# A change to a kernel

A Trainium2 kernel in Tile. Each change is traced through the code before it is run; then its result is given, and at the end why.

## The inputs

From the reference program:

~~~python
D_MODEL = 2048
BATCH = 1
SEQ = 256
DEPTH = 1
HEAD_DIM = 128
N_MEM = 256
GRID_W = 64
DIL_PAIRS = ((128, 1), (512, 4), (2048, 16))
A_HEADS_PER_GROUP = 2
A_HEADS = A_HEADS_PER_GROUP * len(DIL_PAIRS)
A_BLOCK = 64
B_Q_HEADS = 6
B_KV_HEADS = 2
B_QBLOCK = 128
ROPE_THETA = 10000.0
C_HEADS = 4
N_BRANCH = 3
REL_BUCKETS = 32
REL_MAX_DIST = 1024
D_FF = -(-8 * D_MODEL // (3 * 256)) * 256
EPS = 1e-6
NEG = -1e30
A_W = A_HEADS * HEAD_DIM
A_OUT_W = A_HEADS_PER_GROUP * HEAD_DIM
B_QW = B_Q_HEADS * HEAD_DIM
B_KVW = B_KV_HEADS * HEAD_DIM
C_W = C_HEADS * HEAD_DIM
IN_SPLITS = (A_W, A_W, A_W, B_QW, B_KVW, B_KVW, C_W, N_BRANCH * D_MODEL)
IN_W = sum(IN_SPLITS)
NSA_HEADS = 16
NSA_KV_GROUPS = 4
HEADS_PER_GROUP = NSA_HEADS // NSA_KV_GROUPS
NSA_WIDTH = NSA_HEADS * HEAD_DIM
KV_WIDTH = NSA_KV_GROUPS * HEAD_DIM
CMP_LEN = 32
CMP_STRIDE = 16
SLC_LEN = 64
SLC_TOP_N = 16
SLC_LOCAL = 2
FORCE_BONUS = 1e4
WINDOW = 512
WIN_Q_BLOCK = 128
SLC_Q_BLOCK = 32
LRU_WIDTH = 2048
def setup_inputs(seed=0):
    out = dict(first_inputs(seed))
    for name, value in second_inputs(seed + 1).items():
        if name != "x":
            out[name + "_2"] = value
    return out
def setup_inputs(seed=0):
    import zlib
    import numpy as np
    out = dict(_drawn_inputs(seed))
    spreads = {}
    factors = {'g_mix': 6.054,
     'g_qa': 8.0,
     'g_ka': 8.0,
     'g_qb': 8.0,
     'g_kb': 8.0,
     'g_mem': 8.0,
     'g_qc': 8.0,
     'g_kc': 8.0,
     'ada_b_2': 3.202,
     'norm1_g_2': 8.0,
     'cmp_pos_k_2': 8.0,
     'cmp_w1_k_2': 5.49,
     'cmp_w2_k_2': 5.489,
     'cmp_pos_v_2': 45.026,
     'lru_conv_b_2': 8.0,
     'lru_wa_2': 3.602,
     'lru_ba_2': 52.824,
     'lru_bi_2': 25.143,
     'norm2_g_2': 8.0,
     'ffn_conv_b_2': 27.75,
     'final_g_2': 7.397,
     'g_ffn': 2.787}
    for name, (base, spread) in spreads.items():
        noise = np.random.default_rng([zlib.crc32(name.encode()), seed]).standard_normal(out[name].shape)
        drawn = base * np.exp(spread * noise) if base else spread * noise
        out[name] = jnp.asarray(drawn.astype(out[name].dtype))
    for name, factor in factors.items():
        out[name] = (out[name] * factor).astype(out[name].dtype)
    return out
~~~

## The kernel

This version passes the check below. Parts that the changes do not touch are left out, as marked.

~~~python
import math
from collections import deque
from contextlib import ExitStack
import numpy as np
import concourse.bass as bass
import concourse.tile as tile
from concourse import mybir
from concourse._compat import with_exitstack
F32 = mybir.dt.float32
F32R = mybir.dt.float32r
AF = mybir.ActivationFunctionType
OP = mybir.AluOpType
AX = mybir.AxisListType
# ... lines 14 to 18 left out
HD = 128
# ... lines 20 to 23 left out
SCALE = 1.0 / math.sqrt(HD)
_V = {}
_o = 0
for _n, _w in (("g_mix", 16), ("g_mem", 16), ("g_ffn", 16), ("n1", 16), ("n2", 16), ("cw", 64), ("cb", 16),
# ... lines 28 to 32 left out
_C = {}
# ... lines 34 to 37 left out
NC_ = _o
NC0 = _C["cos"][0]
@with_exitstack
def block_kernel(ctx: ExitStack, tc: tile.TileContext, a: dict, out: bass.AP):
    nc = tc.nc
    V, A, PE, G, S = nc.vector, nc.scalar, nc.tensor, nc.gpsimd, nc.sync
    cp = ctx.enter_context(tc.tile_pool(name="cp", bufs=1))
    wp = ctx.enter_context(tc.tile_pool(name="wp", bufs=3))
    u4 = ctx.enter_context(tc.tile_pool(name="u4", bufs=30))
    sp = ctx.enter_context(tc.tile_pool(name="sp", bufs=4))
    ps = ctx.enter_context(tc.tile_pool(name="ps", bufs=8, space=PSUM))
    dp = ctx.enter_context(tc.tile_pool(name="dp", bufs=1, space=DRAM))
    ctx.enter_context(tc.manual_schedule())
    def bank():
        return ps.tile([128, 512], F32, name="bank", tag="bank")
    def u(dt=F32):
        return u4.tile([128, 1024], dt, name="u", tag="u")
    def small(w, nm):
        return sp.tile([128, w], F32, name=nm, tag=nm)
    def half():
# ... lines 58 to 65 stand in the diff
    V.tensor_copy(ones2, onesf)
    sqrt_w = cp.tile([128, 1], F32, name="sqrt_w")
    def vc(n, i=None, w=1):
        lo, hi = _V[n]
        return vec[:, lo:hi] if i is None else vec[:, lo + i:lo + i + w]
    def cc(n):
        lo, hi = _C[n]
        return con[:, lo:hi]
    ident = cc("ident")
    items = []
    def plan(name, lo=0, hi=None):
        ap = a[name]
        for i in range(lo, ap.shape[0] if hi is None else hi):
            items.append(("w", ap[i], ap.shape[2]))
    HALF1 = ((0, 24), (24, 44))
    HALF2 = ((0, 24), (24, 48))
# ... lines 82 to 91 stand in the diff
    plan("w_o")
    def plan_ffn(up, down, nh, halves):
        for lo, hi in halves:
            for m in range(lo, hi):
                plan(up, m, m + 1)
                plan(up, nh + m, nh + m + 1)
            for n in range(4):
                for kg in range(lo // 4, hi // 4):
                    i = n * (nh // 4) + kg
                    plan(down, i, i + 1)
    plan_ffn("ffn1_up", "ffn1_dn", 44, HALF1)
    plan("w2_k")
    plan("w2_v")
    plan("w2_g")
    plan("w2_q")
    plan("w2_m", 0, 16)
    for m in range(16):
        plan("w2_m", 32 + m, 33 + m)
        plan("proj_a", m, m + 1)
    plan("w2_m", 16, 32)
    for m in range(16):
        plan("w2_m", 48 + m, 49 + m)
        plan("proj_b", m, m + 1)
    plan("w_out")
    plan_ffn("ffn2_up", "ffn2_dn", 48, HALF2)
    ada = deque((j, k) for j in (0, 1, 3, 4, 2, 5) for k in range(16))
    seq = []
    for i, it in enumerate(items):
        seq.append(it)
        if i >= 10 and ada and (96 - len(ada)) * 4.0 <= i - 10:
            seq.append(("a",) + ada.popleft())
    assert not ada
    RAW, HL = 3, 5
    raw_t, split_t = {}, {}
    side = deque()
    st = {"dma": 0, "split": 0, "use": 0}
    ada_acc = {}
    c_act = cp.tile([128, 16], F32, name="c_act")
    def emit_dma(i):
        it = seq[i]
        r = wp.tile([128, 2048], F32, name="raw", tag="raw", bufs=RAW)
        if it[0] == "w":
            S.dma_start(r[:, :it[2]], it[1])
        else:
            S.dma_start(r, a["ada_w"][it[1] * 16 + it[2]])
        raw_t[i] = r
    def emit_split(i):
        it = seq[i]
        r = raw_t.pop(i)
        if it[0] == "w":
            hl = []
            for o in range(0, it[2], 1024):
# ... lines 144 to 147 left out
                V.tensor_tensor(l[:, :w], r[:, o:o + w], h[:, :w].bitcast(F32), op=OP.subtract)
                hl.append((h, l))
            split_t[i] = hl
        else:
# ... lines 152 to 154 left out
            for q in range(2):
                src = r[:, q * 1024:(q + 1) * 1024]
                if k == 0:
                    V.tensor_scalar(ada_acc[j][q], src, c_act[:, k:k + 1], None, op0=OP.mult)
                else:
                    V.scalar_tensor_tensor(ada_acc[j][q], src, c_act[:, k:k + 1], ada_acc[j][q],
                                           op0=OP.mult, op1=OP.add)
            if k == 15:
                side.extendleft(reversed(ada_row(j)))
    def prefetch(upto):
        while st["dma"] < min(len(seq), upto):
            emit_dma(st["dma"])
            st["dma"] += 1
    def advance(upto):
        while st["split"] <= min(upto, len(seq) - 1):
            prefetch(st["split"] + 1)
# ... lines 171 to 187 stand in the diff
                f = side.popleft()
                if f is not None:
                    f()
    def drain():
        while side:
            pump()
    def late(f):
        side.extend([None, f])
    def skew(units, lags):
        slots = []
        for s in range(len(units) + lags[-1]):
            fs = [units[s - g][k] for k, g in reversed(list(enumerate(lags))) if 0 <= s - g < len(units)]
            slots.append(lambda fs=fs: [f() for f in fs])
        return slots
    def ch(lst, k):
        return lst[k // 4][:, (k % 4) * 256:(k % 4) * 256 + 256]
    class Act:
# ... lines 205 to 211 left out
        def hi(self, k, t0=0, w=256):
            return self._at(self.h, k, t0, w)
        def lo(self, k, t0=0, w=256):
            return self._at(self.l, k, t0, w)
    def split_chunk(x, k, src):
        A.copy(x.hi(k), src)
        V.tensor_tensor(x.lo(k), src, x.hi(k).bitcast(F32), op=OP.subtract)
    def mm3_d(acc, w, off, x, k0, ks, start=True, stop=True):
        for k in ks:
            o = off + k * 128
            wh, wl = w[o // 1024]
            o %= 1024
            PE.matmul(acc, wh[:, o:o + 128], x.hi(k0 + k), start=start and k == ks[0], stop=False)
            PE.matmul(acc, wh[:, o:o + 128], x.lo(k0 + k), start=False, stop=False)
            PE.matmul(acc, wl[:, o:o + 128], x.hi(k0 + k), start=False, stop=stop and k == ks[-1])
    def gemm_d(x):
        w = get()
# ... lines 229 to 238 stand in the diff
    def gemm_t(x, nk, evac):
        accs = [bank(), bank()]
        for kg in range(nk // 4):
            wt = get()
            for t in range(2):
                for kc in range(4):
                    k = kg * 4 + kc
                    wh, wl = wt[kc // 2]
                    w = slice((kc % 2) * 512, (kc % 2) * 512 + 512)
                    PE.matmul(accs[t], x.hi(k, t * 128, 128), wh[:, w], start=k == 0, stop=False)
                    PE.matmul(accs[t], x.lo(k, t * 128, 128), wh[:, w], start=False, stop=False)
                    PE.matmul(accs[t], x.hi(k, t * 128, 128), wl[:, w], start=False, stop=k == nk - 1)
                if kg == nk // 4 - 1:
                    evac(t, accs[t])
            pump()
    def rstd_of(ssq, n, w):
        v = small(16, "rs_v")[:, :w]
        y = small(16, "rs_y")[:, :w]
        z = small(16, "rs_z")[:, :w]
        V.tensor_scalar(v, ssq, 1.0 / n, EPS, op0=OP.mult, op1=OP.add)
        V.reciprocal(y, v)
        A.activation(y, y, AF.Sqrt)
        V.tensor_tensor(z, y, y, op=OP.mult)
        V.tensor_tensor(z, z, v, op=OP.mult)
        V.tensor_scalar(z, z, -0.5, 1.5, op0=OP.mult, op1=OP.add)
        r = small(16, "rs_r")[:, :w]
        V.tensor_tensor(r, y, z, op=OP.mult)
        return r
# ... lines 267 to 270 left out
    def square(p, n, t, x):
        sq = sp.tile([128, 512], F32, name="sq", tag="w512", bufs=2)
        A.activation(sq, part(x, n, t), AF.Square, accum_out=p[:, 4 * t + n:4 * t + n + 1])
    def row_rstd(p):
        s = small(2, "ssq2")
        V.tensor_reduce(s, p.rearrange("p (t n) -> p t n", t=2), axis=AX.X, op=OP.add)
        return rstd_of(s, D, 2)
    def bcast_T(r, rb):
        b = bank()
        for t in range(2):
            dg = sp.tile([128, 128], F32, name="dg", tag="dg", bufs=1)
            V.tensor_scalar(dg, ident, r[:, t:t + 1], None, op0=OP.mult)
            PE.matmul(b[:, t * 128:t * 128 + 128], onesf, dg, start=True, stop=True)
        V.tensor_copy(rb, b[:, :256])
    def rows_T(x, k):
        b = bank()
        for c in range(2):
            for t in range(2):
                o = ((k + c) % 8) * 128
                PE.transpose(b[:, c * 256 + t * 128:c * 256 + t * 128 + 128], x[t][(k + c) // 8][:, o:o + 128], ident)
# ... lines 291 to 301 stand in the diff
            src = b[:, c * 256:c * 256 + 256]
            g = gain[:, k + c:k + c + 1]
            if c == 0:
                V.tensor_scalar(ch(ft, k + c), src, g, None, op0=OP.mult)
            else:
                A.activation(ch(ft, k + c), src, AF.Identity, scale=g)
    def scale_shift(xt, ft, k, rb, shift):
        f = ch(ft, k)
        s = shift[:, k:k + 1]
        (G if k % 3 == 2 else V).tensor_tensor(f, f, rb, op=OP.mult)
        A.activation(xt.hi(k), f, AF.Identity, bias=s)
        V.scalar_tensor_tensor(xt.lo(k), f, s, xt.hi(k).bitcast(F32), op0=OP.add, op1=OP.subtract)
    def load_rows(src):
        x = [[u(), u()], [u(), u()]]
        for hf in range(2):
            for t in range(2):
                S.dma_start(x[t][hf], src[t * 128:(t + 1) * 128, hf * 1024:(hf + 1) * 1024])
# ... lines 319 to 321 left out
    def ada_row(j):
        d = []
        def split():
            for q in range(2):
# ... lines 326 to 328 left out
                V.tensor_tensor(l, acc, h.bitcast(F32), op=OP.subtract)
                d.append((h, l))
        def total():
            for q in range(2):
# ... lines 333 to 335 left out
                for n in range(2):
                    b = bank()
# ... lines 338 to 340 left out
                    V.tensor_tensor(r[0:1, s], r[0:1, s], b[0:1, :], op=OP.add)
                cols[j] = grow[j:j + 1, :]
                G.dma_start(grow[j:j + 1, q * 1024:(q + 1) * 1024], r[0:1, :])
        return [split, None, total]
    def load_cols(j):
        r = cp.tile([128, 16], F32, name=f"mod{j}")
        G.dma_start(r, bass.AP(tensor=cols[j].tensor, offset=cols[j].offset, ap=[[1, 128], [128, 16]]))
        return r
    def load_bcast(src):
        r = [u(), u()]
        for q in range(2):
            S.dma_start(r[q], bass.AP(tensor=src.tensor, offset=src.offset + q * 1024, ap=[[0, 128], [1, 1024]]))
        return r
    def modulation(js, jc, gain):
        sh, sc = load_cols(js), load_cols(jc)
        V.scalar_tensor_tensor(sc, sc, 1.0, gain, op0=OP.add, op1=OP.mult)
        return sh, sc
    mem = load_rows(a["mem"])
    prefetch(RAW)
    xin = load_rows(a["x"])
    memT, xT = Act(), Act()
    for k in range(0, 16, 2):
        gain_T(mem, memT, k, vc("g_mem"))
    p_mem, p_x = small(8, "ssq8"), small(8, "ssq8")
    advance(0)
    for n in range(4):
        for t in range(2):
            square(p_mem, n, t, mem)
    r_mem = cp.tile([128, 2], F32, name="r_mem")
    r_x = cp.tile([128, 2], F32, name="r_x")
# ... lines 371 to 379 stand in the diff
    gsc = cp.tile([128, 2], F32, name="gsc")
    def make_rope():
        A.activation(c_act, vc("c"), AF.Silu)
        V.tensor_scalar(gsc[:, 0:1], vc("gqa"), SCALE, None, op0=OP.mult)
        V.tensor_scalar(gsc[:, 1:2], vc("gqc"), SCALE, None, op0=OP.mult)
        cs, r = u(), u()
        G.dma_start(cs[:, :512], a["con"][:, NC0:NC0 + 512])
        for i, nm in enumerate(("qb", "kb")):
            src = a["g_" + nm]
            g = cs[:, 512 + i * 128:640 + i * 128]
            G.dma_start(g, bass.AP(tensor=src.tensor, offset=src.offset, ap=[[0, 128], [1, 128]]))
            c_ = r[:, i * 512:i * 512 + 256].rearrange("p (t d) -> p t d", t=2)
            s_ = r[:, i * 512 + 256:i * 512 + 512].rearrange("p (t d) -> p t d", t=2)
            for t in range(2):
                co = cs[:, t * 128:(t + 1) * 128]
                sn = cs[:, 256 + t * 128:256 + (t + 1) * 128]
                V.tensor_tensor(c_[:, t, :], co, g, op=OP.mult)
                V.tensor_tensor(s_[:, t, 0:128:2], sn[:, 0:128:2], g[:, 1:128:2], op=OP.mult)
                V.tensor_tensor(s_[:, t, 1:128:2], sn[:, 1:128:2], g[:, 0:128:2], op=OP.mult)
            rope[nm] = (c_, s_)
    btile = []
    def bias1():
# ... lines 402 to 405 left out
        G.dma_start(tab, a["rel_bias"])
        G.dma_start(hot[:32, :512], a["hot"])
        G.dma_start(hot[:6, 512:1024], a["dil"])
        G.dma_start(bs[:, 512:640], a["con"][:, _C["rev"][0]:_C["rev"][1]])
        fws = []
        def go():
            bb = bank()
            PE.matmul(bb[:6, :], tab, hot[:32, :512], start=True, stop=True)
            V.tensor_tensor(bs[:6, :512], bb[:6, :], hot[:6, 512:1024], op=OP.add)
            G.dma_start(scr, bs[:6, :512])
            for i in range(3):
                fw = u()
                fws.append(fw)
                for q in range(2):
                    G.dma_start(fw[:, q * 384:q * 384 + 384],
                                bass.AP(tensor=scr.tensor, offset=scr.offset + (2 * i + q) * 512,
                                        ap=[[1, 128], [1, 384]]))
        def flip(i):
            bt = u()
            btile.append(bt)
            for q in range(2):
                b = bank()
                PE.matmul(b[:, :384], bs[:, 512:640], fws[i][:, q * 384:q * 384 + 384], start=True, stop=True)
                V.tensor_copy(bt[:, q * 384:q * 384 + 384], b[:, :384])
        side.extend([go, None, None, None] + [lambda i=i: flip(i) for i in range(3)])
    stores = {}
    VN = {"va": 6, "vb": 2, "vc": 4}
# ... lines 433 to 442 left out
    def proj_heads(x, r, cols):
        t4 = None if all(kd in VN for kd, _ in cols) else u()
        def evac(t, acc):
            if t4 is None:
                for i, (kd, h) in enumerate(cols):
                    A.activation(tmj(kd, VN[kd], t, h), acc[:, i * 128:i * 128 + 128], AF.Identity,
                                 scale=r[:, t:t + 1])
                return
            A.activation(t4[:, t * 512:t * 512 + 512], acc, AF.Identity, scale=r[:, t:t + 1])
            if t == 1:
                after()
        def after():
            w = [i for i, (kd, _) in enumerate(cols) if kd not in VN]
            for i, (kd, h) in enumerate(cols):
                if kd in VN:
                    for t in range(2):
                        A.copy(tmj(kd, VN[kd], t, h), t4[:, t * 512 + i * 128:t * 512 + i * 128 + 128])
            i0, n = w[0], len(w)
# ... lines 461 to 490 stand in the diff
                for q, i in enumerate(w[p:p + 2]):
                    for t in range(2):
                        PE.transpose(b[:, q * 256 + t * 128:q * 256 + t * 128 + 128],
                                     t4[:, t * 512 + i * 128:t * 512 + i * 128 + 128], ident)
                for q, i in enumerate(w[p:p + 2]):
                    kd, h = cols[i]
                    sc = {"qa": gsc[:, 0:1], "ka": vc("gka"), "qb": SCALE, "kb": 1.0,
                          "qc": gsc[:, 1:2], "kc": vc("gkc")}[kd]
                    A.activation(dm(kd, h), b[:, q * 256:q * 256 + 256], AF.Identity, scale=sc)
        gemm_t(x, 16, evac)
    oT1 = Act()
    def softmax(S_ap, P_ap, n):
        nm = small(8, "nm")
        l = small(8, "l")
        V.tensor_reduce(nm[:, :n], S_ap, axis=AX.X, op=OP.max, negate=True)
        for i in range(n):
            A.activation(P_ap[:, i], S_ap[:, i], AF.Exp, bias=nm[:, i:i + 1], accum_out=l[:, i:i + 1])
        V.reciprocal(l[:, :n], l[:, :n])
        for i in range(n):
            V.tensor_scalar(P_ap[:, i], P_ap[:, i], l[:, i:i + 1], None, op0=OP.mult)
    def unit_plain(qn, h, kn, kh, vn, xk):
        d = {}
        def s1():
            b = bank()
# ... lines 515 to 517 left out
            softmax(b.rearrange("p (t k) -> p t k", t=2), d["p"][:, :512].rearrange("p (t k) -> p t k", t=2), 2)
        def s2():
            b = bank()
# ... lines 521 to 525 left out
        def s3():
            b = bank()
            for kt in range(2):
                PE.matmul(b[:, :256], tmj(vn, VN[vn], kt, kh), d["p"][:, 512 + kt * 256:768 + kt * 256],
                          start=kt == 0, stop=kt == 1)
            split_chunk(oT1, xk, b[:, :256])
        return [s1, s2, s3]
    def unit_a(j):
        d = {}
        def s1():
            d["s"] = [u(), u()]
            for gi in range(3):
                h = 2 * gi + j
                b = bank()
                for t in range(2):
                    PE.matmul(b[:, t * 256:t * 256 + 256], dm("qa", h, t * 128, 128), dm("ka", h),
                              start=True, stop=True)
                for t in range(2):
# ... lines 544 to 552 stand in the diff
                b = bank()
                for kt in range(2):
                    for t in range(2):
                        PE.transpose(b[:, kt * 256 + t * 128:kt * 256 + t * 128 + 128],
                                     d["s"][t][:, gi * 256 + kt * 128:gi * 256 + kt * 128 + 128], ident)
                o = (gi % 2) * 512
                V.tensor_copy(d["p"][gi // 2][:, o:o + 512], b)
        def s3():
            b = bank()
            for gi in range(3):
                for kt in range(2):
                    o = (gi % 2) * 512 + kt * 256
# ... lines 565 to 578 stand in the diff
    for c in range(8):
        if c == 1:
# ... lines 581 to 595 stand in the diff
        acc = gemm_d(xT)
        t = half()
# ... lines 598 to 621 stand in the diff
        w = get()
        for i in range(4):
            m = 4 * g + i
            V.tensor_tensor(gt[i], gt[i], branch(w, i, 4, 8), op=OP.mult)
            V.tensor_tensor(gt[i], gt[i], ch(mg, m), op=OP.add)
            split_chunk(mT, m, gt[i])
    x1 = load_rows(a["x"])
    x1T = Act()
    p1 = cp.tile([128, 8], F32, name="p1")
# ... lines 631 to 643 stand in the diff
            warm_sqrt()
        gemm_t(mT, 16, lambda t, acc, n=n: fin_o(n, t, acc))
    rb1 = cp.tile([128, 256], F32, name="rb1")
    def ffn(first, nh, halves, up, act, finish):
        for lo, hi in halves:
            hid = Act()
            for m in range(lo, hi):
                g = act(m)
                split_chunk(hid, m - lo, g)
                pump()
            for n in range(4):
# ... lines 655 to 661 stand in the diff
        g, v = half(), half()
        V.tensor_tensor(g, ag, rb1, op=OP.mult)
        A.activation(g, g, AF.Silu)
        if m:
            av = gemm_d(x1T)
        V.tensor_tensor(v, av, rb1, op=OP.mult)
        V.tensor_tensor(g, g, v, op=OP.mult)
        return g
    p2 = cp.tile([128, 8], F32, name="p2")
    x2d = dp.tile([256, D], F32, name="x2d")
    f2 = [None] * 4
    late_m = {}
    def early(x, ft, p, gain, n, t):
        square(p, n, t, x)
        if t == 1:
            ft[n] = u()
            for k in (4 * n, 4 * n + 2):
                f = lambda k=k: gain_store(x, ft, k, gain)
                if n < 3:
                    late(f)
                else:
                    f()
    def fin1(last, n, t, acc):
        V.tensor_tensor(part(x1, n, t), part(x1, n, t), acc, op=OP.add)
        if last:
            if n == 0 and t == 0:
                late_m["1"] = modulation(0, 1, vc("n1"))
            early(x1, f2, p2, late_m["1"][1], n, t)
            if n == 2 and t == 1:
                warm_sqrt()
    ffn(x1T, 44, HALF1, "ffn1", act1, fin1)
    def finish_norm(p, ft, shift, rb):
        bcast_T(row_rstd(p), rb)
# ... lines 695 to 700 stand in the diff
        for hf in range(2):
            G.dma_start(x2d[t * 128:(t + 1) * 128, hf * 1024:(hf + 1) * 1024], x1[t][hf])
    kall = [u() for g in range(4)]
    kcT, vcT = u(), u()
    cmpu = u()
    vcmp = cmpu[:16, 0:512].rearrange("p (g f) -> p g f", g=4)
    w2t = cmpu[:, 512:768]
    A.dma_start(w2t, a["cmp_w2"])
    def cmp_steps(nm):
        d = {"w": {}}
        src = kcT if nm == "k" else vcT
        pos = vc("pk") if nm == "k" else vc("pv")
        def load(i):
            w = u()
            A.dma_start(w, a["cmp_w1"][(0 if nm == "k" else 4) + i])
            d["w"][i] = w
        def prep():
            d["b"] = [u(), u()]
            for i in range(2):
                V.tensor_tensor(d["b"][i].rearrange("p (g l) -> p g l", l=16), src.rearrange("p (g l) -> p g l", l=16),
                                pos[:, None, i * 16:i * 16 + 16].to_broadcast([128, 64, 16]), op=OP.add)
            load(0)
            load(1)
        def run(i):
            if i == 0:
                d["acc"] = bank()
            w = d["w"].pop(i)
# ... lines 728 to 734 left out
            if i == 3:
                hs = half()
                A.activation(hs[:63, :128], d["acc"][:63, :128], AF.Gelu_apprx_tanh)
                d["hs"] = hs
        def fin1():
            b = bank()
            PE.transpose(b[:, :63], d["hs"][:63, :128], ident[:63, :63])
            A.copy(d["hs"][:, 128:191], b[:, :63])
        def fin2():
            ht = d["hs"][:, 128:191]
            b = bank()
# ... lines 746 to 757 left out
    for nm in ("kc", "vc", "ks", "kw"):
        for g in range(4):
            if nm == "kc" and g == 0:
                pair.extend(gemm_d2(hT))
            acc = pair.popleft() if pair else gemm_d(hT)
            if nm in ("kc", "vc"):
# ... lines 764 to 769 left out
            pump()
        if nm == "kc":
            side.extend(cmp_steps("k"))
        if nm == "vc":
            side.extend(cmp_steps("v"))
    vs, vw = u(), u()
    for dst in (vs, vw):
        gemm_t(hT, 16, lambda t, acc, dst=dst: A.copy(dst[:, t * 512:t * 512 + 512], acc))
    gates = cp.tile([128, 2, 48], F32, name="gates")
    gd = half()
    A.activation(gd[:48], gemm_d(hT)[:48], AF.Sigmoid)
    def gates_T():
        b = bank()
# ... lines 783 to 785 left out
    qT = [u() for _ in range(4)]
    oT = Act()
    def unit_nsa(h):
        g = h // 4
        d = {}
        def s1():
            ka = kall[g]
            b0, b1, b2 = bank(), bank(), bank()
            q0, q1 = ch(qT, h)[:, 0:128], ch(qT, h)[:, 128:256]
# ... lines 795 to 799 left out
            V.tensor_tensor(s[:, 0:272], b0[:, :272], cc("m0"), op=OP.add)
            V.tensor_tensor(s[:, 272:544], b1[:, :272], cc("m1"), op=OP.add)
            V.tensor_tensor(s[:, 544:800], b2[:, :256], cc("m0")[:, :256], op=OP.add)
            nm, l, f = small(8, "nm"), small(8, "l"), small(8, "f")
            nv = nm[:, :6].rearrange("p (t b) -> p t b", t=2)
            V.tensor_reduce(nv[:, 0, 1:3], s[:, 0:256].rearrange("p (b k) -> p b k", b=2), axis=AX.X, op=OP.max,
                            negate=True)
            blk = s[:, 272:272 + 2 * 272].rearrange("p (c x) -> p c x", c=2)
            for b_ in range(2):
                V.tensor_reduce(nv[:, 1, 1 + b_:2 + b_], blk[:, :, b_ * 128:b_ * 128 + 128], axis=AX.XY, op=OP.max,
                                negate=True)
            V.tensor_reduce(nv[:, :, 0], s[:, 0:544].rearrange("p (t x) -> p t x", t=2)[:, :, 256:272],
                            axis=AX.X, op=OP.max, negate=True)
# ... lines 813 to 822 left out
        def s2():
# ... lines 824 to 828 left out
            for b_ in range(2):
                b = bank()
# ... lines 831 to 838 left out
        def s3():
            p, c = d["p"], d["c"]
            b = bank()
# ... lines 842 to 849 left out
        return [s1, s2, s3]
    side.append(gates_T)
    for m in range(16):
        acc = gemm_d(hT)
        A.activation(ch(qT, m), acc, AF.Identity, scale=SCALE)
        if m == 3:
            side.extend(skew([unit_nsa(h) for h in range(16)], (0, 1, 2)))
        pump()
# ... lines 858 to 861 left out
    def log_sigmoid():
        e_, z_, z2, pl = (small(16, x) for x in ("rs_v", "rs_y", "rs_z", "rs_r"))
        A.activation(e_, vc("lam"), AF.Abs)
        A.activation(e_, e_, AF.Exp, scale=-1.0)
        V.tensor_scalar(z_, e_, 2.0, None, op0=OP.add)
        V.reciprocal(z_, z_)
        V.tensor_tensor(z_, z_, e_, op=OP.mult)
        V.tensor_tensor(z2, z_, z_, op=OP.mult)
        V.memset(pl, 1.0 / 17)
        for i in (15, 13, 11, 9, 7, 5, 3, 1):
            V.tensor_tensor(pl, pl, z2, op=OP.mult)
            V.tensor_scalar(pl, pl, 1.0 / i, None, op0=OP.add)
        V.tensor_tensor(pl, pl, z_, op=OP.mult)
        V.tensor_scalar(e_, vc("lam"), 0.0, None, op0=OP.min)
        V.scalar_tensor_tensor(pl, pl, -2.0, e_, op0=OP.mult, op1=OP.add)
        V.tensor_scalar(lsa, pl, 8.0, None, op0=OP.mult)
        V.tensor_scalar(lst, pl, -4.0, None, op0=OP.mult)
    log_sigmoid()
    uu = [u() for _ in range(4)]
    for m in range(16):
        acc = gemm_d(hT)
        dst = ch(uu, m)
        w = lambda j: vec[:, _V["cw"][0] + j * 16 + m:_V["cw"][0] + j * 16 + m + 1]
        A.activation(dst, acc, AF.Identity, bias=vc("cb", m), scale=w(3))
        for j in (2, 1, 0):
            s = 3 - j
            V.scalar_tensor_tensor(dst[:, s:256], acc[:, 0:256 - s], w(j), dst[:, s:256], op0=OP.mult, op1=OP.add)
        pump()
    drain()
# ... lines 891 to 895 left out
    def lru_unit(q):
        d = {}
        def gate(which, pr):
            w = wai[q]
            b = bank()
# ... lines 901 to 903 left out
            for i in (2 * pr, 2 * pr + 1):
                A.activation(d["ri"][which][:, i * 256:i * 256 + 256], b[:, (i % 2) * 256:(i % 2) * 256 + 256],
                             AF.Sigmoid, bias=vc("ba" if which == 0 else "bi", 4 * q + i))
        def s1():
# ... lines 908 to 910 left out
        def s2():
# ... lines 912 to 914 left out
            for i in range(4):
                s = slice(i * 256, i * 256 + 256)
                A.activation(d["v"][:, s], d["ri"][0][:, s], AF.Tanh, scale=lst[:, 4 * q + i:4 * q + i + 1])
            V.tensor_tensor(uu[q], uu[q], d["ri"][1], op=OP.mult)
        def s3():
            r = d["ri"][0]
            for i in range(4):
                s = slice(i * 256, i * 256 + 256)
                A.activation(r[:, s], r[:, s], AF.Exp, scale=lsa[:, 4 * q + i:4 * q + i + 1])
            V.scalar_tensor_tensor(uu[q], r, 1.0, uu[q], op0=OP.add, op1=OP.mult)
        def s4():
            A.activation(d["v"], d["v"], AF.Sqrt, bias=tiny)
        def s5():
            V.tensor_tensor(d["v"], d["v"], uu[q], op=OP.mult)
            for i in range(4):
                s = slice(i * 256, i * 256 + 256)
                V.tensor_tensor_scan(uu[q][:, s], d["ri"][0][:, s], d["v"][:, s], 0.0, op0=OP.mult, op1=OP.add)
        return [s1, s2, s3, s4, s5]
    for q in range(4):
        side.append(lambda q=q: lru_load(q))
        side.append(None)
        side.extend(lru_unit(q))
    merged = [u() for _ in range(4)]
    for m in range(16):
        acc = gemm_d(hT)
        g = half()
        A.activation(g, acc, AF.Sigmoid)
        pump()
        acc = gemm_d(oT)
        V.tensor_tensor(ch(merged, m), g, acc, op=OP.mult)
        pump()
    drain()
    oB = Act()
    for m in range(16):
        acc = gemm_d(hT)
        g = half()
        A.activation(g, acc, AF.Gelu_apprx_tanh)
        V.tensor_tensor(g, g, ch(uu, m), op=OP.mult)
        split_chunk(oB, m, g)
        pump()
    mT2 = Act()
    for m in range(16):
        acc = gemm_d(hT)
        g = half()
        A.activation(g, acc, AF.Sigmoid)
        acc = gemm_d(oB)
        V.tensor_tensor(g, g, acc, op=OP.mult)
        V.tensor_tensor(g, g, ch(merged, m), op=OP.add)
        split_chunk(mT2, m, g)
        pump()
    drain()
    x3 = load_rows(x2d)
    g1 = load_bcast(cols[2])
    sh2, sc2 = modulation(3, 4, vc("n2"))
    f3 = [None] * 4
    p3 = cp.tile([128, 8], F32, name="p3")
    def add_gated(x, g, n, t, acc):
        f = sp.tile([128, 512], F32, name="agf", tag="w512", bufs=2)
        V.tensor_tensor(f, acc, g[n // 2][:, (n % 2) * 512:(n % 2) * 512 + 512], op=OP.mult)
        V.tensor_tensor(part(x, n, t), part(x, n, t), f, op=OP.add)
# ... lines 975 to 977 left out
    for n in range(4):
        if n == 3:
            drain()
            warm_sqrt()
        gemm_t(mT2, 16, lambda t, acc, n=n: fin_out(n, t, acc))
# ... lines 983 to 986 left out
    def act2(m):
        f0 = _V["fw"][0]
        w = lambda j: vec[:, f0 + j * 48 + m:f0 + j * 48 + m + 1]
        ag, av = gemm_d2(x3T) if m == 0 else (gemm_d(x3T), None)
        g = half()
        A.activation(g, ag, AF.Identity, bias=vc("fb", m), scale=w(2))
        V.scalar_tensor_tensor(g[:, 1:256], ag[:, 0:255], w(1), g[:, 1:256], op0=OP.mult, op1=OP.add)
        V.scalar_tensor_tensor(g[:, 2:256], ag[:, 0:254], w(0), g[:, 2:256], op0=OP.mult, op1=OP.add)
        A.activation(g, g, AF.Gelu_apprx_tanh)
        if av is None:
            av = gemm_d(x3T)
        V.tensor_tensor(g, g, av, op=OP.mult)
        return g
    def fin2(last, n, t, acc):
        add_gated(x3, g2, n, t, acc)
        if last:
            square(p4, n, t, x3)
# ... lines 1004 to 1009 left out
    for hf in range(2):
        for t in range(2):
            if t == 0:
                A.activation(x3[t][hf], x3[t][hf], AF.Identity, scale=r[:, t:t + 1])
            else:
                V.tensor_scalar(x3[t][hf], x3[t][hf], r[:, t:t + 1], None, op0=OP.mult)
            S.dma_start(out[0, t * 128:(t + 1) * 128, hf * 1024:(hf + 1) * 1024], x3[t][hf])
# ... lines 1017 to 1029 left out
def _constants():
    con = np.zeros((128, NC_), np.float32)
    con[:, :128] = np.eye(128, dtype=np.float32)
# ... lines 1033 to 1036 left out
    cf = np.repeat(cos, 2, axis=1)
    sf = np.stack([-sin, sin], axis=-1).reshape(256, 128)
    lo = _C["cos"][0]
    con[:, lo:lo + 256] = cf.reshape(2, 128, 128).transpose(1, 0, 2).reshape(128, 256)
    lo = _C["sin"][0]
    con[:, lo:lo + 256] = sf.reshape(2, 128, 128).transpose(1, 0, 2).reshape(128, 256)
# ... lines 1043 to 1047 left out
    lo = _C["rev"][0]
    con[:, lo:lo + 128] = np.eye(128, dtype=np.float32)[::-1]
    lo = _C["m0"][0]
    con[:, lo:lo + 272] = np.concatenate([tri, tri, cmask(p)], 1)
    lo = _C["m1"][0]
    con[:, lo + 256:lo + 272] = cmask(p + 128)
# ... lines 1054 to 1063 left out
    return con, hot, dil
def _layout(inp):
    f = {k: np.asarray(v) for k, v in inp.items()}
    con, hot, dil = _constants()
# ... lines 1068 to 1072 left out
    vec = np.concatenate([
        _cols(f["g_mix"]), _cols(f["g_mem"]), _cols(f["g_ffn"]), _cols(f["norm1_g_2"]), _cols(f["norm2_g_2"]),
# ... lines 1075 to 1083 left out
    return {
        "x": f["x"][0], "mem": f["mem"][0], "con": con, "hot": hot, "dil": dil, "vec": vec,
        "rel_bias": f["rel_bias"], "g_qb": f["g_qb"], "g_kb": f["g_kb"],
        "w_mem": _b_tiles(f["w_mem_kv"][0]), "w_in_b": _b_tiles(f["w_in"][0][:, :4096]),
        "w_gt": _a_tiles(f["w_in"][0][:, 4096:]),
        "w_br_a": _group(_a_tiles(f["w_br_a"][0]), 8), "w_br_b": _group(_a_tiles(f["w_br_b"][0]), 2),
# ... lines 1090 to 1115 left out
~~~

## The check

Each version is built for the chip and then run in the instruction-level simulator with its race detector on. The run must end, and the outputs must be finite and agree with the reference within bounds. A version can fail by a data race, a semaphore race, a deadlock, NaN or inf, wrong values, a read of memory that it has not written, or a refusal by the build. The simulator fills memory that was never written with NaN and refuses most reads of bytes that still belong to an earlier tile. Tile gives a tile its slot at its first write; tiles of one tag take their slots in the order in which the code first writes them, while other ready work may be reordered; a deadlock over slots is found when the kernel is built. The race detector takes semaphore waits and drains, with what follows from them, as order. Queue order serves between TensorE's matmuls and transposes, except in the row-tile case below; on another engine it does not order a compute instruction's write after an earlier compute instruction's read, whatever the distance. It also counts as data races, when nothing orders them, two engines on one PSUM bank and 32-partition quadrant, reads included; two matmuls from different row tiles of one tiling mode into one bank and quadrant; and two Pool instructions in which different Q7 cores both read or both write the same 16 partitions, the cores being counted from each operand's start partition. A wait on an engine's compute instruction covers its earlier compute instructions. Most reads of SBUF or PSUM bytes last written under another tensor's name are refused, padding included.

## Change 1, to the kernel above

~~~diff
--- before.py
+++ after.py
@@ -58,8 +58,9 @@
         return sp.tile([128, 256], F32, name="half", tag="half", bufs=8)
     con = cp.tile([128, NC0], F32, name="con")
     vec = cp.tile([128, NV], F32, name="vec")
-    G.dma_start(con, a["con"][:, :NC0])
-    G.dma_start(vec, a["vec"])
+    S.dma_start(con[:, :128], a["con"][:, :128])
+    S.dma_start(vec, a["vec"])
+    G.dma_start(con[:, 128:], a["con"][:, 128:NC0])
     onesf = cp.tile([128, 128], F32, name="onesf")
     V.memset(onesf, 1.0)
     ones2 = cp.tile([128, 128], F32R, name="ones2")
@@ -82,10 +83,9 @@
     plan("w_mem")
     plan("w_in_b")
     plan("w_gt", 0, 16)
-    for g in range(8):
-        plan("w_gt", 16 + 2 * g, 18 + 2 * g)
-        plan("w_br_b", g, g + 1)
     plan("w_br_a")
+    plan("w_gt", 16, 32)
+    plan("w_br_b")
     for g in range(4):
         plan("w_gt", 32 + 4 * g, 36 + 4 * g)
         plan("w_br_c", g, g + 1)
@@ -171,17 +171,18 @@
             emit_split(st["split"])
             st["split"] += 1
             prefetch(st["split"] + RAW)
+    def advance_w(n):
+        j = st["use"]
+        while j < len(seq) and n:
+            advance(j)
+            n -= seq[j][0] == "w"
+            j += 1
     def get():
+        advance_w(2)
         while seq[st["use"]][0] == "a":
             st["use"] += 1
-        i = st["use"]
         st["use"] += 1
-        n, j = 0, i
-        while j < len(seq) and n <= 1:
-            advance(j)
-            n += seq[j][0] == "w"
-            j += 1
-        return split_t.pop(i)
+        return split_t.pop(st["use"] - 1)
     def pump(n=1):
         for _ in range(n):
             if side:
@@ -229,10 +230,12 @@
         acc = bank()[:, :256]
         mm3_d(acc, w, 0, x, 0, range(16))
         return acc
-    def gemm_d2(x):
+    def gemm_d2(x, at12=None):
         w0, w1 = get(), get()
         a0, a1 = bank()[:, :256], bank()[:, :256]
         for k in range(16):
+            if k == 12 and at12:
+                at12()
             mm3_d(a0, w0, 0, x, 0, range(k, k + 1), start=k == 0, stop=k == 15)
             mm3_d(a1, w1, 0, x, 0, range(k, k + 1), start=k == 0, stop=k == 15)
         return a0, a1
@@ -291,11 +294,13 @@
         return b
     def gain_T(x, xt, k, gain):
         b = rows_T(x, k)
+        g = [gain[:, k + c:k + c + 1] for c in range(2)]
+        src = [b[:, c * 256:c * 256 + 256] for c in range(2)]
         for c in range(2):
-            src = b[:, c * 256:c * 256 + 256]
-            g = gain[:, k + c:k + c + 1]
-            A.activation(xt.hi(k + c), src, AF.Identity, scale=g)
-            V.scalar_tensor_tensor(xt.lo(k + c), src, g, xt.hi(k + c).bitcast(F32), op0=OP.mult, op1=OP.subtract)
+            A.activation(xt.hi(k + c), src[c], AF.Identity, scale=g[c])
+        for c in range(2):
+            V.scalar_tensor_tensor(xt.lo(k + c), src[c], g[c], xt.hi(k + c).bitcast(F32),
+                                   op0=OP.mult, op1=OP.subtract)
     def gain_store(x, ft, k, gain):
         b = rows_T(x, k)
         for c in range(2):
@@ -371,9 +376,6 @@
     rb_x = cp.tile([128, 256], F32, name="rb_x")
     V.tensor_copy(r_mem, row_rstd(p_mem))
     def x_norm():
-        for n in range(4):
-            for t in range(2):
-                square(p_x, n, t, xin)
         V.tensor_copy(r_x, row_rstd(p_x))
         bcast_T(r_x, rb_x)
     rope = {}
@@ -461,30 +463,33 @@
             tv = t4.rearrange("p (t h d) -> p t h d", t=2, h=4)
             sq = u()
             sv = sq.rearrange("p (t h d) -> p t h d", t=2, h=4)
-            ss = small(16, "hs")[:, :2 * n]
-            ssv = ss.rearrange("p (t h) -> p t h", t=2)
-            for t in range(2):
-                V.tensor_tensor(sv[:, t, :n], tv[:, t, i0:i0 + n], tv[:, t, i0:i0 + n], op=OP.mult)
-            V.tensor_reduce(ssv, sv[:, :, :n], axis=AX.X, op=OP.add)
-            rh = rstd_of(ss, HD, 2 * n)
-            rv = rh.rearrange("p (t h) -> p t h", t=2)
-            for t in range(2):
-                V.tensor_tensor(tv[:, t, i0:i0 + n], tv[:, t, i0:i0 + n],
-                                rv[:, t, :, None].to_broadcast([128, n, 128]), op=OP.mult)
+            d = {}
+            def sums():
+                ss = small(16, "hs")[:, :2 * n]
+                for t in range(2):
+                    V.tensor_tensor(sv[:, t, :n], tv[:, t, i0:i0 + n], tv[:, t, i0:i0 + n], op=OP.mult)
+                V.tensor_reduce(ss.rearrange("p (t h) -> p t h", t=2), sv[:, :, :n], axis=AX.X, op=OP.add)
+                d["r"] = rstd_of(ss, HD, 2 * n).rearrange("p (t h) -> p t h", t=2)
+            def scale():
+                for t in range(2):
+                    V.tensor_tensor(tv[:, t, i0:i0 + n], tv[:, t, i0:i0 + n],
+                                    d["r"][:, t, :, None].to_broadcast([128, n, 128]), op=OP.mult)
             rn = [i for i in w if cols[i][0] in ("qb", "kb")]
-            if rn:
+            def turn(t):
                 c_, s_ = rope[cols[rn[0]][0]]
                 j0, m = rn[0], len(rn)
-                for t in range(2):
-                    y = tv[:, t, j0:j0 + m]
-                    z = sv[:, t, j0:j0 + m]
-                    V.tensor_tensor(z[:, :, 0:128:2], y[:, :, 1:128:2],
-                                    s_[:, t, None, 0:128:2].to_broadcast([128, m, 64]), op=OP.mult)
-                    V.tensor_tensor(z[:, :, 1:128:2], y[:, :, 0:128:2],
-                                    s_[:, t, None, 1:128:2].to_broadcast([128, m, 64]), op=OP.mult)
-                    V.tensor_tensor(y, y, c_[:, t, None, :].to_broadcast([128, m, 128]), op=OP.mult)
-                    V.tensor_tensor(y, y, z, op=OP.add)
-            late(lambda: trans(w))
+                y = tv[:, t, j0:j0 + m]
+                z = sv[:, t, j0:j0 + m]
+                V.tensor_tensor(z[:, :, 0:128:2], y[:, :, 1:128:2],
+                                s_[:, t, None, 0:128:2].to_broadcast([128, m, 64]), op=OP.mult)
+                V.tensor_tensor(z[:, :, 1:128:2], y[:, :, 0:128:2],
+                                s_[:, t, None, 1:128:2].to_broadcast([128, m, 64]), op=OP.mult)
+                V.tensor_tensor(y, y, c_[:, t, None, :].to_broadcast([128, m, 128]), op=OP.mult)
+                V.tensor_tensor(y, y, z, op=OP.add)
+            side.extend([sums, scale])
+            if rn:
+                side.extend([lambda: turn(0), lambda: turn(1)])
+            side.append(lambda: trans(w))
         def trans(w):
             for p in range(0, len(w), 2):
                 b = bank()
@@ -544,9 +549,9 @@
                     o = (h % 2) * 384 + (1 - t) * 128
                     V.tensor_tensor(d["s"][t][:, gi * 256:gi * 256 + 256], b[:, t * 256:t * 256 + 256],
                                     btile[h // 2][:, o:o + 256], op=OP.add)
-            for t in range(2):
-                sv = d["s"][t][:, :768].rearrange("p (o k) -> p o k", o=1)
-                softmax(sv, sv, 1)
+        def sm(t):
+            sv = d["s"][t][:, :768].rearrange("p (o k) -> p o k", o=1)
+            softmax(sv, sv, 1)
         def s2():
             d["p"] = [u(), u()]
             for gi in range(3):
@@ -565,14 +570,15 @@
                     PE.matmul(b[:, :256], tmj("va", 6, kt, 2 * gi + j), d["p"][gi // 2][:, o:o + 256],
                               start=gi == 0 and kt == 0, stop=gi == 2 and kt == 1)
             split_chunk(oT1, j, b[:, :256])
-        return [s1, s2, s3]
-    side.append(make_rope)
+        return [s1, lambda: sm(0), lambda: sm(1), s2, s3]
     for k in range(0, 16, 4):
         side.append(lambda k=k: [gain_T(xin, xT, k, vc("g_mix")), gain_T(xin, xT, k + 2, vc("g_mix"))])
     proj_heads(memT, r_mem, [("kc", i) for i in range(4)])
+    for t in range(2):
+        side.append(lambda t=t: [square(p_x, n, t, xin) for n in range(4)])
     side.append(x_norm)
+    side.append(make_rope)
     proj_heads(memT, r_mem, [("vc", i) for i in range(4)])
-    drain()
     order = ([("qa", i) for i in range(6)] + [("ka", i) for i in range(6)] + [("va", i) for i in range(6)]
              + [("qb", i) for i in range(6)] + [("kb", i) for i in range(2)] + [("vb", i) for i in range(2)]
              + [("qc", i) for i in range(4)])
@@ -581,15 +587,45 @@
             bias1()
         proj_heads(xT, r_x, order[4 * c:4 * c + 4])
         if c == 4:
-            side.extend([None] + skew([unit_a(0), unit_a(1)], (0, 2, 3)))
+            side.extend(unit_a(0) + unit_a(1) + [lambda: done.add("a")])
     units = [unit_plain("qb", h, "kb", h // 3, "vb", 2 + h) for h in range(6)]
     units += [unit_plain("qc", h, "kc", h, "vc", 8 + h) for h in range(4)]
-    side.extend(skew(units, (0, 2, 3)))
-    ga1 = [u() for _ in range(4)]
+    units[5][2] = lambda f=units[5][2]: [f(), done.add("b")]
+    side.extend(skew(units, (0, 1, 2)))
+    done = set()
+    def until(step):
+        while step not in done:
+            pump()
+    def branch(w, i, nk, k0):
+        acc = bank()[:, :256]
+        mm3_d(acc, w, i * nk * 128, oT1, k0, range(nk))
+        return acc
     mg = [u() for _ in range(4)]
+    gb1 = [u() for _ in range(4)]
     for m in range(16):
-        acc = gemm_d(xT)
-        V.tensor_tensor(ch(ga1, m), acc, rb_x, op=OP.mult)
+        V.tensor_tensor(ch(mg, m), gemm_d(xT), rb_x, op=OP.mult)
+        pump()
+    until("a")
+    for i in range(4):
+        A.activation(mg[i], mg[i], AF.Sigmoid)
+    for g in range(2):
+        w = get()
+        for i in range(8):
+            m = 8 * g + i
+            V.tensor_tensor(ch(mg, m), ch(mg, m), branch(w, i, 2, 0), op=OP.mult)
+        pump()
+    for m in range(16):
+        V.tensor_tensor(ch(gb1, m), gemm_d(xT), rb_x, op=OP.mult)
+        pump()
+    until("b")
+    for g in range(8):
+        if g % 2 == 0:
+            A.activation(gb1[g // 2], gb1[g // 2], AF.Sigmoid)
+        w = get()
+        for i in range(2):
+            m = 2 * g + i
+            V.tensor_tensor(ch(gb1, m), ch(gb1, m), branch(w, i, 6, 2), op=OP.mult)
+            V.tensor_tensor(ch(mg, m), ch(mg, m), ch(gb1, m), op=OP.add)
         pump()
     drain()
     def gate1(m):
@@ -598,24 +634,6 @@
         V.tensor_tensor(t, acc, rb_x, op=OP.mult)
         A.activation(t, t, AF.Sigmoid)
         return t
-    def branch(w, i, nk, k0):
-        acc = bank()[:, :256]
-        mm3_d(acc, w, i * nk * 128, oT1, k0, range(nk))
-        return acc
-    for g in range(8):
-        gt = [gate1(m) for m in (2 * g, 2 * g + 1)]
-        if g == 2:
-            for i in range(4):
-                A.activation(ga1[i], ga1[i], AF.Sigmoid)
-        w = get()
-        for i in range(2):
-            V.tensor_tensor(ch(mg, 2 * g + i), gt[i], branch(w, i, 6, 2), op=OP.mult)
-    for g in range(2):
-        w = get()
-        for i in range(8):
-            m = 8 * g + i
-            V.tensor_tensor(ch(ga1, m), ch(ga1, m), branch(w, i, 2, 0), op=OP.mult)
-            V.tensor_tensor(ch(mg, m), ch(mg, m), ch(ga1, m), op=OP.add)
     mT = Act()
     for g in range(4):
         gt = [gate1(4 * g + i) for i in range(4)]
@@ -631,13 +649,11 @@
     def fin_o(n, t, acc):
         V.tensor_tensor(part(x1, n, t), part(x1, n, t), acc, op=OP.add)
         square(p1, n, t, x1)
-        if t == 1:
-            for k in (4 * n, 4 * n + 2):
-                f = lambda k=k: gain_T(x1, x1T, k, vc("g_ffn"))
-                if n < 3:
-                    late(f)
-                else:
-                    f()
+        if t == 1 and n < 3:
+            late(lambda: x1_chunks(n))
+    def x1_chunks(n):
+        for k in (4 * n, 4 * n + 2):
+            gain_T(x1, x1T, k, vc("g_ffn"))
     for n in range(4):
         if n == 3:
             drain()
@@ -655,7 +671,7 @@
                 gemm_t(hid, hi - lo, lambda t, acc, n=n: finish(lo > 0, n, t, acc))
     def act1(m):
         if m == 0:
-            ag, av = gemm_d2(x1T)
+            ag, av = gemm_d2(x1T, lambda: x1_chunks(3))
             bcast_T(row_rstd(p1), rb1)
         else:
             ag = gemm_d(x1T)
@@ -695,6 +711,8 @@
         xt = Act()
         for k in range(16):
             scale_shift(xt, ft, k, rb, shift)
+            if k == 3:
+                advance_w(2)
         return xt
     hT = finish_norm(p2, f2, late_m["1"][0], half())
     for t in range(2):
~~~

### Trace

**Step 1. The hunks in diff order.**
- The loads of `con` and `vec` are split over S and G, with `con` at columns 0:128 and 128:NC0.
- The `plan` order becomes `w_br_a`, `w_gt` 16..31, `w_br_b`.
- `get()` now calls the new `advance_w(2)`, which touches the `raw` slots, the split tiles and `side`.
- `gemm_d2` takes an `at12` callback, issued between accumulating matmuls.
- `gain_T` reads its bank A, A, V, V instead of A, V, A, V.
- `x_norm` loses its squares, which become two `side` steps writing `p_x`.
- `after()` is broken into queued `sums`, `scale`, `turn` and `trans` steps.
- `unit_a` gets five steps.
- `make_rope` moves from the head of `side` to behind `x_norm`, and the `drain()` after the memory projections is removed.
- `done`/`until` and a new order of the branch gates appear.
- `x1_chunks(3)` moves into `act1(0)`.
- `finish_norm` gets an `advance_w(2)` at k == 3.

**Step 2. The constant loads.** `_constants` writes the identity into `con[:, :128]`, and that range goes through S. The rest goes through G, and together they cover 0..NC0. `vec` is loaded whole. Tile puts waits on tile accesses, so no reader needs queue order here. Closed.

**Step 3. Plan order against use order.** After the projections come 16 `gemm_d(xT)` on `w_gt` 0..15, then two `get()` with `branch(w, i, 2, 0)`. At i = 7 the offset is 7·2·128 = 1792, and the last block ends at 2048. Then come 16 `gemm_d`, then eight `get()` with six blocks for each of i = 0, 1, which is 1536 columns. The plan lists the same 16, 2, 16, 8. This closes on the counts.

**Step 4. `get()` itself.** `advance_w(2)` starts at `st["use"]` and runs until two "w" entries are split. "a" entries on the way are split too, without lowering n. Skipping "a" afterwards passes only entries already split, and `split_t.pop(st["use"] - 1)` takes the first "w". So splits happen in a `get()`, before that group's `pump()`.

**Step 5. `gain_T` banks.** Could V read c = 0 while A reads c = 1 of the same bank? The pair is within one PSUM tensor, and the Tile description says that same-bank accesses of two engines are serialized. V also needs `xt.hi`, which A writes. Closed by that serialization.

**Step 6. `make_rope` and the lost `drain()`.** `make_rope` is the only printed writer of `c_act`: `A.activation(c_act, vc("c"), AF.Silu)`. Its readers are "a" entries in `emit_split`: `V.tensor_scalar(ada_acc[j][q], src, c_act[:, k:k + 1], ...)` for k = 0. Does the first reader now come before the writer?

The position of the first "a": the loop appends after item i when `i >= 10 and ada and (96 - len(ada)) * 4.0 <= i - 10`. At i = 10, 0 ≤ 0 holds. So seq[0..10] are weights, seq[11] is ("a", 0, 0), and seq[12] is item 11.

The item count: `w_mem` serves two `proj_heads` of four groups each, so items 0..7. Its 1024 output columns give the same eight. `w_in_b` begins at item 8.

The queue: four `gain_T` steps are appended. In the "kc" projection, groups 0, 1 and 2 pump three of them. At group 3 the evacuation at t == 1 calls `after()`, which appends sums, scale and trans (`rn` is empty for "kc"). Then the pump takes the fourth gain step.

Next are appended square t0, square t1, `x_norm` and `make_rope`. The queue is sums, scale, trans, sq0, sq1, `x_norm`, `make_rope`: seven steps.

The "vc" projection has four pumps: sums, scale, trans, sq0. It appends nothing, because `t4 is None`. Left are sq1, `x_norm`, `make_rope`, and no `drain()` follows.

Projection c = 0:
- group 0: `get()` at use = 8 splits 8 and 9, then the pump runs sq1;
- group 1: `get()` at use = 9 splits 9 and 10, then the pump runs `x_norm`;
- group 2: `get()` at use = 10 calls `advance(10)`, `advance(11)`, `advance(12)`. `advance(11)` is `emit_split` of ("a", 0, 0), which reads `c_act[:, 0:1]`. Only afterwards does the pump run `make_rope`.

The reader is thus emitted one pump ahead of the only writer. A dependency tracker cannot make a read wait for a write that the code issues later; it makes that write wait for the read instead. `c_act` is a `cp` tile with nothing in it at that time.

**Step 7. Could something rescue it?** Left-out lines 152 to 154 stand before the `for q` loop of the "a" arm; what they hold is not seen, but the loop that reads `c_act` is printed. Could an ada row have been put on the front of `side`, or another pump exist? `ada_row` is queued at k == 15, dozens of items later, and would only delay `make_rope`. No other pump lies between. In the old code `make_rope` was the first step of `side` and was pumped in the first "kc" group, so the old order held. The finding stands.

**Step 8. `r_x` at c = 0.** Its evacuation comes in group 3, and `x_norm` ran in the pump of group 1. The squares t0 and t1 ran before it. `xT` was filled during "kc". Fine.

**Step 9. `done` before its definition.** The queue after c = 4 holds four steps, plus ten of `unit_a` and the `done.add("a")` step as number 15. Projections 5 to 7 pump 12, so that step waits until after `done = set()`. `until("a")` finds it already run, and `until("b")` likewise.

**Step 10. `gemm_d2` with `at12`.** Chunks 12 to 15 are written before k = 12 reads them. Fewer than eight banks are open. The callback's transposes go to their own banks, so they do not disturb the two open groups. `late(lambda: x1_chunks(n))` binds fin_o's own n, and after `drain()` at n == 3 the first three have run.

**Step 11. Weighing.** One fault was found, and it is certain on every schedule: the first modulation multiply reads `c_act` before any write. The expected result is a refused read of memory never written. If the read were let through, NaN would spread into `ada_acc`, so a NaN verdict comes second. The forecast is a failure by the unwritten read.

Verdict before the run: it reads memory that it has not written, or goes out of bounds (chance of passing: 5 in 100).

### Result

The version read memory that it had not written, or went out of bounds.

~~~text
RuntimeError: Attempt to read data for sbuf tensor c_act_84 (id: 11) accessed memory that's uninitialized
~~~

## Trying a fix

Step 6 found this fault: the message's `c_act_84` is the `c_act` that `emit_split` of seq[11] reads in group 2 of c = 0, one pump before `make_rope` writes it. The write must come by group 1's pump, so `make_rope` changes places with `x_norm`.

~~~diff
--- before.py
+++ after.py
@@ -577,6 +577,6 @@
     for t in range(2):
         side.append(lambda t=t: [square(p_x, n, t, xin) for n in range(4)])
+    side.append(make_rope)
     side.append(x_norm)
-    side.append(make_rope)
     proj_heads(memT, r_mem, [("vc", i) for i in range(4)])
     order = ([("qa", i) for i in range(6)] + [("ka", i) for i in range(6)] + [("va", i) for i in range(6)]
~~~

Groups 0, 1 and 2 of c = 0 now pump the second squares, `make_rope` and `x_norm`. `c_act` is written before group 2's `get()`, and `r_x` before group 3's evacuation. The pump count is unchanged, and `x_norm` takes no `u` tile. The margin is one pump on each side. A later fault, which the first one stopped from showing, remains the main risk. Chance of passing: 84 in 100.

The patched version passed the check.

The run confirms that `c_act` is now written before it is read, and no second fault showed; the patched version was not run on a chip. It cures the order, giving up only `make_rope`'s place behind `x_norm`. "The margin is one pump on each side" is false: both steps land in the last pump that serves. Queueing `make_rope` ahead of the squares would leave it more slack.

## Why change 1 failed

The rule, from the code and the description of dependency tracking, is that a read depends only on writes issued before it. The message names the tensor and no instruction; by the printed lines the k = 0 multiply of seq[11] is the only read of `c_act` issued before `make_rope`. In the earlier passing kernel `make_rope` headed `side` and a `drain()` followed the "vc" projection.

By the code a chip would be harmed too: the k = 0 term of the first modulation row would be multiplied by stale SBUF bytes. That is not run.

The trace in hindsight. The forecast before the first run was right, and step 6 decided it; its count of pumps holds. Its "splits 8 and 9" and "splits 9 and 10" are loose: the `get()` before had already split the first of each pair, which does not touch the finding. Step 9's count also holds, and the swap leaves the number of queued steps as it was.

Step 7 left lines 152 to 154 open; the message settles that nothing there wrote `c_act` before the read. Step 6's "only printed writer" likewise rested on the printed lines. The single error does not by itself settle the doubts closed in steps 5, 9 and 10, but the patched version keeps those parts and passed the check.

To carry over. When a queued setup step is moved back or a drain behind it is removed, list every tile it writes and find the first emitted reader, including readers inside prefetch or split calls that run before the group's pump. Count pumps against that reader.
